# A change to a kernel

A Trainium2 kernel in Tile. Each change is traced through the code before it is run; then its result is given, and at the end why.

## The inputs

From the reference program:

~~~python
D_MODEL = 1024
BATCH = 1
SEQ = 512
DEPTH = 2
HEAD_DIM = 64
MIX_WIDTH = D_MODEL
A_HEADS = 4
DIFF_QK_DIM = HEAD_DIM // 2
DIFF_V_DIM = HEAD_DIM
B_HEADS = 6
C_HEADS = 6
DILATED_PATTERNS = ((128, 1), (512, 4), (2048, 16))
Q_BLOCK = 128
ROPE_THETA = 10000.0
D_FF = 2816
CONV_WIDTH = 3
NORM_EPS = 1e-6
SUBLN_EPS = 1e-5
FORGET_BIAS_INIT = 4.0
A_Q = A_HEADS * 2 * DIFF_QK_DIM
A_K = A_HEADS * 2 * DIFF_QK_DIM
A_V = A_HEADS * DIFF_V_DIM
B_W = B_HEADS * HEAD_DIM
C_W = C_HEADS * HEAD_DIM
IN_COLS = A_Q + A_K + A_V + 3 * B_W + 3 * C_W + C_HEADS
kernel_name = 'hybrid_diff_dilated_fox_block'
_drawn_inputs = setup_inputs
def setup_inputs(seed: int = 0) -> dict:
    key = jax.random.key(seed)
    ks = jax.random.split(key, 18)
    f32 = jnp.float32
    n = jax.random.normal
    return {
        'x': n(ks[0], (BATCH, SEQ, D_MODEL), f32),
        'c': n(ks[1], (BATCH, D_MODEL), f32),
        'w_mod': n(ks[2], (DEPTH, D_MODEL, 6 * D_MODEL), f32) * (0.5 * D_MODEL ** -0.5),
        'b_mod': n(ks[3], (DEPTH, 6 * D_MODEL), f32) * 0.02,
        'g_attn': 1.0 + 0.02 * n(ks[4], (DEPTH, D_MODEL), f32),
        'w_in': n(ks[5], (DEPTH, D_MODEL, IN_COLS), f32) * D_MODEL ** -0.5,
        'diff_lambda': n(ks[6], (DEPTH, 4, DIFF_QK_DIM), f32) * 0.1,
        'subln_g': 1.0 + 0.02 * n(ks[7], (DEPTH, DIFF_V_DIM), f32),
        'forget_bias': FORGET_BIAS_INIT + 0.5 * n(ks[8], (DEPTH, C_HEADS), f32),
        'w_out': n(ks[9], (DEPTH, MIX_WIDTH, D_MODEL), f32) * MIX_WIDTH ** -0.5,
        'g_mlp': 1.0 + 0.02 * n(ks[10], (DEPTH, D_MODEL), f32),
        'w_up': n(ks[11], (DEPTH, D_MODEL, 2 * D_FF), f32) * D_MODEL ** -0.5,
        'conv_w': n(ks[12], (DEPTH, CONV_WIDTH, D_FF), f32) * CONV_WIDTH ** -0.5,
        'conv_b': n(ks[13], (DEPTH, D_FF), f32) * 0.02,
        'w_down': n(ks[14], (DEPTH, D_FF, D_MODEL), f32) * D_FF ** -0.5,
        'g_final': 1.0 + 0.02 * n(ks[15], (D_MODEL,), f32),
    }
def setup_inputs(seed=0):
    import zlib
    import numpy as np
    out = dict(_drawn_inputs(seed))
    spreads = {}
    factors = {'g_attn': 8.0,
     'diff_lambda': 8.0,
     'subln_g': 8.0,
     'forget_bias': 3.026,
     'g_mlp': 6.97,
     'conv_b': 8.0,
     'g_final': 2.853}
    for name, (base, spread) in spreads.items():
        noise = np.random.default_rng([zlib.crc32(name.encode()), seed]).standard_normal(out[name].shape)
        drawn = base * np.exp(spread * noise) if base else spread * noise
        out[name] = jnp.asarray(drawn.astype(out[name].dtype))
    for name, factor in factors.items():
        out[name] = (out[name] * factor).astype(out[name].dtype)
    return out
~~~

## The kernel

This version passes the check below. Parts that the changes do not touch are left out, as marked.

~~~python
import math
from contextlib import ExitStack
import concourse.bass as bass
import concourse.tile as tile
from concourse import mybir
from concourse._compat import with_exitstack
F32 = mybir.dt.float32
F32R = mybir.dt.float32r
AF = mybir.ActivationFunctionType
ALU = mybir.AluOpType
AX = mybir.AxisListType
SEQ = 512
DM = 1024
DEPTH = 2
DFF = 2816
KC = DM // 128
FC = DFF // 128
NCONST = 1408
VZ = 262
ORDER = [(k, "AABBBCCC".index(k) + int(n)) for k, n in "B0 B1 A0 C0 A1 C1 B2 C2".split()]
QKB = 14
C_CM, C_BM, C_ID, C_TRI, C_BLK = 0, 512, 1024, 1152, 1280
# ... lines 23 to 48 left out
):
    nc = tc.nc
    PS = bass.MemoryType.PSUM
    V, A, T, G = nc.vector, nc.scalar, nc.tensor, nc.gpsimd
    const = ctx.enter_context(tc.tile_pool(name="const", bufs=1))
    xp = ctx.enter_context(tc.tile_pool(name="xp", bufs=1))
    hs = ctx.enter_context(tc.tile_pool(name="hs", bufs=28))
    rawp = ctx.enter_context(tc.tile_pool(name="rawp", bufs=3))
    wp = ctx.enter_context(tc.tile_pool(name="wp", bufs=2))
    mrp = ctx.enter_context(tc.tile_pool(name="mrp", bufs=2))
    tp = ctx.enter_context(tc.tile_pool(name="tp", bufs=4))
    sp = ctx.enter_context(tc.tile_pool(name="sp", bufs=1))
    sm = ctx.enter_context(tc.tile_pool(name="sm", bufs=8))
    mm = ctx.enter_context(tc.tile_pool(name="mm", bufs=3, space=PS))
    ps_s = ctx.enter_context(tc.tile_pool(name="ps_s", bufs=2, space=PS))
    ps_t = ctx.enter_context(tc.tile_pool(name="ps_t", bufs=2, space=PS))
    ps_o = ctx.enter_context(tc.tile_pool(name="ps_o", bufs=1, space=PS))
    def tmp(name, tag):
        if tag == "rp":
            return rpp[0].tile([128, SEQ], F32, tag=tag, name=name, bufs=4)
        return tp.tile([128, SEQ], F32, tag=tag, name=name, bufs=4)
    rpp = [None]
    ropep = [None]
    aux = []
    def tick():
        for g in list(aux):
            if next(g, StopIteration) is StopIteration:
                aux.remove(g)
    def drain(gens):
        while any(g in aux for g in gens):
            tick()
    cst = const.tile([128, NCONST], F32, name="cst")
    ident = cst[:, C_ID:C_ID + 128]
    tri = cst[:, C_TRI:C_TRI + 128]
    ones = const.tile([128, 128], F32, name="ones")
    blk = cst[:, C_BLK:C_BLK + 128]
    scb = const.tile([128, 1024], F32, name="scb")
    eps = const.tile([128, 2], F32, name="eps")
    x = xp.tile([128, KC, SEQ], F32, name="x")
    gA = const.tile([128, DEPTH, KC], F32, name="gA")
    gM = const.tile([128, DEPTH, KC], F32, name="gM")
    gF = const.tile([128, KC], F32, name="gF")
    bm = const.tile([128, DEPTH, 48], F32, name="bm")
    cw = const.tile([128, DEPTH, 3, FC], F32, name="cw")
    cb = const.tile([128, DEPTH, FC], F32, name="cb")
    sg = const.tile([128, DEPTH], F32, name="sg")
    fb = const.tile([128, DEPTH, 6], F32, name="fb")
    lpt = []
    modc = const.tile([128, DEPTH, 48], F32, name="modc")
    scl = const.tile([128, DEPTH, 2, KC], F32, name="scl")
    nlam = const.tile([128, DEPTH], F32, name="nlam")
    plan = []
    for l in range(DEPTH):
        def qkv(idx, at="wp"):
            p = ORDER[idx][1]
            return [(wqk[l, 2 * p], 1024, at), (wqk[l, 2 * p + 1], 1024, at)]
        plan += qkv(0, "pt") + [(wvz[l, 0], 4 * VZ, "wp"), (wvz[l, 1], 4 * VZ, "wp")]
        for idx in range(8):
            if idx < 7:
                plan += qkv(idx + 1)
            if idx < 6:
                plan += [(wv[l, idx // 2, idx % 2], 1024, "wp")]
        nout = 5
        for m in range(nout):
            plan += [(wout[l, m], 896, "wp")]
        plan += [(woutl[l], 1024, "pt")]
        for m in range(nout, 8):
            plan += [(wout[l, m], 896, "wp" if m < 7 else "pt")]
        for c in range(FC):
            if c in SCH:
                plan += [((wup[l, 2 * c + 1], wup[l, 2 * c]), f, "st") for f in range(7)]
            else:
                plan += [(wup[l, j], 1024, "wx" if j == 2 else "wp") for j in (2 * c, 2 * c + 1)]
        for m in range(KC):
            for b in range(0, FC, 8):
                n = min(8, FC - b)
                plan += [(wdown[l, m, :, 128 * b:128 * (b + n)], 128 * n, "wp" if m < 7 else "hs" if n == 8 else "wx")]
    class Weights:
        def __init__(self):
            self.raw, self.w = {}, {}
            self.nd = self.nh = self.nl = self.nu = 0
            self.pt = None
            self.loads, self.live, self.sums, self.tags, self.wx = [], set(), {}, {}, None
            for i, (src, n, at) in enumerate(plan):
                if at != "st":
                    self.loads.append((i, src, n))
                elif n == 0:
                    self.loads += [(i, s, 1024) for s in src]
        def dma(self, upto):
            while self.nd < len(self.loads) and self.loads[self.nd][0] < upto:
                i, src, n = self.loads[self.nd]
                old = self.nd - 3
                if old in self.live and "st" in (plan[i][2], plan[self.loads[old][0]][2]):
                    return
                t = rawp.tile([128, 4 * VZ], F32, tag="raw", name="raww")
                nc.sync.dma_start(out=t[:, 0:n], in_=src)
                self.raw.setdefault(i, []).append((self.nd, t))
                self.live.add(self.nd)
                self.nd += 1
        def form(self, i):
            f = plan[i][1]
            if f == 0:
                self.dma(i + 1)
            (nu, up), (ng, gate) = self.raw[i - f]
            a11, a12, a21, a22 = gate[:, 0:512], gate[:, 512:1024], up[:, 0:512], up[:, 512:1024]
            s = self.sums
            def add(name, a, b):
                s[name] = tmp(name, "ev")
                V.tensor_tensor(out=s[name], in0=a, in1=b, op=ALU.add)
            if f == 1:
                add("s3", a11, a21)
            elif f == 2:
                add("s1", a21, a22)
                add("s2", s["s1"], a11)
            elif f == 6:
                add("s4", a12, s["s2"])
            src = (lambda: a11, lambda: s["s3"], lambda: s["s2"], lambda: a22, lambda: s["s1"], lambda: a12,
                   lambda: s["s4"])[f]()
            tag = min(("wx", "whi", "wlo"), key=self.held().count)
            if tag == "wx":
                t = self.wx.tile([128, 1024], F32R, tag="wx", name="wst", bufs=2)
            else:
                t = wp.tile([128, 4 * VZ], F32R, tag=tag, name="wst")
            self.tags[i] = (tag,)
            A.activation(out=t[:, 0:512], in_=src, func=AF.Copy)
            V.tensor_tensor(out=t[:, 512:1024], in0=src, in1=t[:, 0:512].bitcast(F32), op=ALU.subtract)
# ... lines 175 to 180 left out
        def hi(self, upto):
            while self.nh < min(upto, len(plan)):
# ... lines 183 to 188 left out
                self.dma(i + 1)
                if at == "pt" and self.pt is None:
                    return
                res = []
# ... lines 193 to 197 left out
                else:
                    if at == "wp":
                        h = wp.tile([128, 4 * VZ], F32R, tag="whi", name="whi")
                        lo = wp.tile([128, 4 * VZ], F32R, tag="wlo", name="wlo")
                    elif at == "wx":
                        h, lo = (self.wx.tile([128, 1024], F32R, tag="wx", name="wxd", bufs=2) for _ in range(2))
                    else:
                        t = self.pt.tile([128, 2, 1024], F32R, tag="vv", name="wv", bufs=2)
# ... lines 206 to 215 left out
                if self.nh <= i:
                    return
                if plan[i][2] == "st":
                    self.nl += 1
                    continue
                n, raw = self.raw.pop(i)[0]
                self.live.discard(n)
                for c, m, h, lo in self.w[i]:
                    V.tensor_tensor(out=lo[:, 0:m], in0=raw[:, c:c + m], in1=h[:, 0:m].bitcast(F32), op=ALU.subtract)
                self.nl += 1
        def use(self):
            i = self.nu
            self.lo(i + 1)
            self.nu += 1
            res = self.w.pop(i)
            if plan[i][2] == "st":
                return res
            def cols(c0, c1):
                for c, m, h, lo in res:
                    if c <= c0 < c + m:
                        return h[:, c0 - c:c1 - c], lo[:, c0 - c:c1 - c]
            return cols
        def held(self):
            res = []
            for i in range(self.nu - 2, self.nh):
                if i == self.nu - 2 and plan[i][2] != "st":
                    continue
                res += self.tags.get(i, {"wp": ("whi", "wlo"), "wx": ("wx", "wx")}.get(plan[i][2], ()))
            return res
        def step(self):
            i = self.nh
            if i >= len(plan) or self.nl < i:
                return False
            held = self.held()
            if plan[i][2] == "st":
                return min(held.count(t) for t in ("wx", "whi", "wlo")) < 2
            return plan[i][2] == "wp" and held.count("whi") < 2 and held.count("wlo") < 2
        def pump(self, q):
            if any(p[2] == "st" for p in plan[self.nu - 2:self.nu + 3]):
                if q == 0:
                    self.dma(self.nu + 9)
                elif q in (1, 2) and self.step():
                    self.lo(self.nh + 1)
                return
            if q == 0:
                self.dma(self.nu + 2)
            elif q == 1:
                self.hi(self.nu + 1)
            elif q == 2:
                self.lo(self.nu + 1)
    W = Weights()
    def mod_load(l, ci, q=nc.sync):
        raw = mrp.tile([128, 1024], F32, tag="raw", name="rawm")
        q.dma_start(out=raw, in_=wmod[l, ci])
        return raw
    def mod_gen2(units):
        raws = [mod_load(*u, G) for u in units[:2]]
        for _ in range(4):
            yield
        for n, (l, u) in enumerate(units):
            g = mod_stream(l, u, raws[n])
            for i in range(MODY):
                with tc.high_priority(offset=-200), tc.issue_after(anchor[0]):
                    next(g, None)
                    if i == 2 and n + 2 < len(units):
                        raws.append(mod_load(*units[n + 2], G))
                yield
    def mod_stream(l, ci, raw=None):
        part, m = divmod(ci, 8)
        if raw is None:
            raw = mod_load(l, ci)
            yield
        dst = modc[:, l, ci:ci + 1]
        V.tensor_tensor_reduce(out=raw, in0=raw, in1=scb, scale=1.0, scalar=bm[:, l, ci:ci + 1],
                               op0=ALU.mult, op1=ALU.add, accum_out=dst)
        yield
        yield
        yield
        if m < 7:
            return
        c = slice(8 * part, 8 * part + 8)
        if part in (1, 4):
            g = gA if part == 1 else gM
            V.scalar_tensor_tensor(out=scl[:, l, part // 4, :], in0=modc[:, l, c], scalar=1.0,
                                   in1=g[:, l, :], op0=ALU.add, op1=ALU.mult)
    def mod_gen(units, off):
        for l, u in units:
            g = mod_stream(l, u)
            while True:
                with tc.high_priority(offset=-off), (tc.issue_after(anchor[0]) if anchor[0] else ExitStack()):
                    if next(g, StopIteration) is StopIteration:
                        break
                yield
    def split_gen(src, hi, lo):
        A.activation(out=hi, in_=src, func=AF.Copy)
        yield
        V.tensor_tensor(out=lo, in0=src, in1=hi.bitcast(F32), op=ALU.subtract)
        yield
    def pair_tiles(pool, tag, name):
        hi = pool.tile([128, SEQ], F32R, tag=tag, name=name + "h")
        lo = pool.tile([128, SEQ], F32R, tag=tag, name=name + "l")
        return hi, lo
    def mm3(ps, w, rhs, first, last, c=slice(0, SEQ), lo_last=False):
        T.matmul(ps[:, c], w[0], rhs[0][:, c], start=first, stop=False, skip_group_check=True)
        if lo_last:
            T.matmul(ps[:, c], w[1], rhs[0][:, c], start=False, stop=False, skip_group_check=True)
            T.matmul(ps[:, c], w[0], rhs[1][:, c], start=False, stop=last, skip_group_check=True)
            return
        T.matmul(ps[:, c], w[0], rhs[1][:, c], start=False, stop=False, skip_group_check=True)
        T.matmul(ps[:, c], w[1], rhs[0][:, c], start=False, stop=last, skip_group_check=True)
    def feat_q(ps, w, act, first=True, last=True, k0=0):
        n = len(act)
        for k in range(n):
            mm3(ps, w(128 * (k0 + k), 128 * (k0 + k) + 128), act[k], first and k == 0, last and k == n - 1)
            W.pump(k)
            yield
    ss = {}
    anchor = [None, None]
    gate = [None]
    last_silu = [None]
    H0, H1 = slice(0, 64), slice(64, 128)
    HALVES = (slice(0, SEQ // 2), slice(SEQ // 2, SEQ))
    ALL = slice(0, SEQ)
    def sq_add(k, c=ALL):
        if k == 0:
            ss["acc"] = tmp("sqacc", "e")
            A.activation(out=ss["acc"], in_=x[:, k, :], func=AF.Square)
        else:
            sq = tmp("sq", "ev")
            A.activation(out=sq[:, c], in_=x[:, k, c], func=AF.Square)
            V.tensor_tensor(out=ss["acc"][:, c], in0=ss["acc"][:, c], in1=sq[:, c], op=ALU.add)
    def rstd_part(r, c=ALL, ps=None, load=True):
        if ps is None:
            ps = ps_t.tile([128, SEQ], F32, tag="pt", name="ssps")
            T.matmul(ps[:, c], ones, ss["acc"][:, c], start=True, stop=True)
        if c.start == 0 and load:
            with tc.issue_after(last_silu[0]):
                ss["pre"] = A.preload_act_table_set("natural_log_exp_and_others").ins
        with tc.issue_after(ss["pre"]):
            A.activation(out=r[:, c], in_=ps[:, c], func=AF.Ln, bias=eps[:, 0:1], scale=1.0 / DM)
        A.activation(out=r[:, c], in_=r[:, c], func=AF.Exp, scale=-0.5)
    def h_part(h, l, which, k, r, c=ALL, ps=False):
        if len(h) == k:
            h.append(pair_tiles(hs, "hs", "h"))
        hi, lo = h[k]
        t = (mm, ps_t)[k % 2].tile([128, SEQ], F32, tag=("mm", "pt")[k % 2], name="ht") if ps else tmp("ht", "e")
        sh = modc[:, l, 24 * which + k:24 * which + k + 1]
        V.scalar_tensor_tensor(out=t[:, c], in0=x[:, k, c], scalar=scl[:, l, which, k:k + 1], in1=r[:, c],
                               op0=ALU.mult, op1=ALU.mult)
        anchor[1] = A.activation(out=hi[:, c], in_=t[:, c], func=AF.Identity, bias=sh, scale=1.0).ins
        anchor[0] = V.scalar_tensor_tensor(out=lo[:, c], in0=t[:, c], scalar=sh, in1=hi[:, c].bitcast(F32),
                                           op0=ALU.add, op1=ALU.subtract).ins
    def norm_start(l, which, n):
        h, r = [], tmp("rstd", "e")
        rstd_part(r, HALVES[0], load=(which == 0))
        for k in range(n):
            h_part(h, l, which, k, r, HALVES[0])
        return h, r
    def gated_add(l, part, m, ps, c=ALL):
        g = modc[:, l, 8 * part + m:8 * part + m + 1]
        ins = V.scalar_tensor_tensor(out=x[:, m, c], in0=ps[:, c], scalar=g, in1=x[:, m, c], op0=ALU.mult, op1=ALU.add).ins
        sq_add(m, c)
        gate[0] = ins
    class Init:
        pass
    def load_rope(kind):
        t = ropep[0].tile([128, 2, SEQ], F32, tag="rope", name="rope")
        nc.sync.dma_start(out=t, in_=rope["AB".index(kind)].rearrange("c p t -> p c t"))
        return t
    def attn_init(l, unit=None, ps0=None, nst=None):
        st = Init()
        h, r = nst or ([], ps_o.tile([128, SEQ], F32, tag="o", name="rstd"))
        st.h = h
        n0 = len(h)
        st.qps = [ps_s.tile([128, SEQ], F32, tag="s", name="qkps") for _ in range(2)]
        ws = []
        def q_part(k, c):
            first, last = k == 0, k == KC - 1
            for j in range(2):
                mm3(st.qps[j], ws[j](128 * k, 128 * k + 128), h[k], first, last, c, unit is None and c is HALVES[1])
        for half, c in enumerate(HALVES if unit is None else (ALL,)):
            if half or nst is None:
                rstd_part(r, c, ps0)
            for k in range(KC):
# ... lines 400 to 405 left out
                q_part(k, c)
                if half == 1 and k in (1, 3, 5):
                    W.pump(k // 2)
        return st
    def prep():
        lp = lpt[0]
        for l in range(DEPTH):
            lam_init = 0.8 - 0.6 * math.exp(-0.3 * l)
            V.tensor_scalar(out=sg[:, l:l + 1], in0=sg[:, l:l + 1], scalar1=1.0 - lam_init, scalar2=None, op0=ALU.mult)
            pr = sm.tile([128, 2, 32], F32, tag="lam", name="pr", bufs=1)
            V.tensor_tensor(out=pr, in0=lp[:, l, 0::2, :], in1=lp[:, l, 1::2, :], op=ALU.mult)
            sd = sm.tile([128, 2], F32, tag="lam2", name="sd", bufs=1)
# ... lines 418 to 422 left out
    def layer_attn(l, ap, mods, st, rt0):
# ... lines 424 to 428 left out
        def v_post(q, cols):
            vv = vvs[q]
            for t in range(2):
                src = [cols(2 * t + b).rearrange("p (h d) -> p h d", h=4) for b in range(2)]
                for b in range(2):
                    A.activation(out=vv[:, 2 * t + b, :, 0:64], in_=src[b], func=AF.Copy)
                yield
                for b in range(2):
                    V.tensor_tensor(out=vv[:, 2 * t + b, :, 64:128], in0=src[b],
                                    in1=vv[:, 2 * t + b, :, 0:64].bitcast(F32), op=ALU.subtract)
                yield
        vps = {}
        z = sm.tile([128, 4, 6], F32, tag="z0", name="z", bufs=1)
        def v_half(q, half):
            nb, n = (1, VZ) if q == 0 else (2, 256)
            if half == 0:
                pools = {"m": (mm, "mm"), "t": (ps_t, "pt"), "o": (ps_o, "o")}
                vps[q] = [pools[c][0].tile([128, SEQ], F32, tag=pools[c][1], name="vps")
# ... lines 447 to 449 left out
            for j in range(4):
                k = 4 * half + j
                wc = w(n * j, n * j + n)
                for tb in range(4):
                    b = slice(128 * tb, 128 * tb + 128)
                    d = pss[tb // nb][:, 256 * (tb % nb):256 * (tb % nb) + n]
                    go = k == 0 and tb % nb == 0
                    en = k == KC - 1
                    T.matmul(d, h[k][0][:, b], wc[0], start=go, stop=False, skip_group_check=True)
# ... lines 459 to 462 left out
            if half == 1:
# ... lines 464 to 466 left out
                vvs[q] = ap.tile([128, 4, 4, 128], F32R, tag="vv", name="vv", bufs=2)
                aux.append(v_post(q, lambda tb: pss[tb // nb][:, 256 * (tb % nb):256 * (tb % nb) + 256]))
        def stack_gen(src, side, res, pair=None):
            R = (H0, H1)
            def sub(out, h):
                V.tensor_tensor(out=out, in0=src[R[h]], in1=res[h][R[h]].bitcast(F32), op=ALU.subtract)
            for h in range(2):
# ... lines 474 to 483 left out
                if dup is not None:
                    A.activation(out=dup, in_=src[R[h]], func=AF.Copy)
                if side == 1 and pair is None:
                    A.activation(out=res[2 + h][R[1 - h]], in_=res[2 + h][R[h]].bitcast(F32), func=AF.Copy)
                yield
# ... lines 489 to 495 left out
        def qk_post(idx, side, ps, kind):
            n = 2 + 2 * side if kind == "B" else 4
            res = [ap.tile([128, SEQ], F32R, tag="qk", name="qk", bufs=QKB) for _ in range(n)]
# ... lines 499 to 530 left out
        def rope_tile(kind):
            if kind not in rt:
                rt.clear()
                rt[kind] = load_rope(kind)
            return rt[kind]
        qkdone = set()
        def done(idx):
            return (idx, 0) in qkdone and (idx, 1) in qkdone
        def qk_chunk(idx, side):
            ps = mm.tile([128, SEQ], F32, tag="mm", name="qkps")
            yield from feat_q(ps, W.use(), h)
            g = qk_post(idx, side, ps, ORDER[idx][0])
            next(g)
            aux.append(g)
        def after(g):
            while True:
                with tc.issue_after(anchor[0]), tc.issue_after(anchor[1]):
                    if next(g, StopIteration) is StopIteration:
                        return
                yield
        def fz_post():
            def small(tag, shape=(128, 4, 6), dt=F32):
                return sm.tile(list(shape), dt, tag=tag, name=tag, bufs=1)
# ... lines 554 to 575 left out
            pf = ps_t.tile([128, SEQ], F32, tag="pt", name="pf")
# ... lines 577 to 599 left out
            pa = ps_t.tile([128, SEQ], F32, tag="pt", name="pa")
            for tb in range(4):
                T.transpose(pa[0:48, 128 * tb:128 * tb + 128], au[:, tb].rearrange("p s h c -> p (s h c)"), ident)
            aT = ap.tile([48, SEQ], F32R, tag="aug", name="aT", bufs=1)
# ... lines 604 to 608 left out
        def out_part(m):
            ops[m] = mm.tile([128, SEQ], F32, tag="mm", name="ops") if m < 3 else ps_s.tile([128, SEQ], F32, tag="s", name="ops")
            w = W.use()
            for k in range(7):
                while o[k] is None:
                    tick()
                mm3(ops[m], w(128 * k, 128 * k + 128), o[k], k == 0, False)
                W.pump(k)
                yield
# ... lines 618 to 628 left out
        def fill(idx, share):
            f = fills[idx]
            f[2] += share * f[1]
            n = 0
            while f[0] and f[2] > 0.3:
                if next(f[0][0], StopIteration) is StopIteration:
                    f[0].pop(0)
# ... lines 636 to 647 left out
        def emit_S(b):
# ... lines 649 to 652 left out
            if kind != "A":
                s = ps_s.tile([128, SEQ], F32, tag="s", name="s")
# ... lines 655 to 662 left out
            for mp in range(2):
                s = ps_s.tile([128, SEQ], F32, tag="s", name="s")
# ... lines 665 to 667 left out
        def emit_max(b):
# ... lines 669 to 673 left out
            for s in S.pop(b):
                e = tmp("e", "e")
                nm = sm.tile([128, 1], F32, tag="nm", name="nm")
# ... lines 677 to 680 left out
        def emit_exp(b):
            idx, kind, hh, i = blocks[b]
            n = 128 * (i + 1)
            if hh == 0 and i == 0:
                dens[idx] = sm.tile([128, 4, 2], F32, tag="dens", name="dens", bufs=3)
            res = []
            for mp, (e, nm) in enumerate(E[b]):
                den = sm.tile([128, 1], F32, tag="den", name="den") if mp else dens[idx][:, i, hh:hh + 1]
                anchor[1] = A.activation(out=e[:, 0:n], in_=e[:, 0:n], func=AF.Exp, bias=nm, scale=-1.0, accum_out=den).ins
                res.append((e, den))
            E[b] = res
        dens = {}
        def emit_norm(b):
            idx, kind, hh, i = blocks[b]
            n = 128 * (i + 1)
            e0, den0 = E[b][0]
            if kind == "A":
                e1, den1 = E[b][1]
                rd = sm.tile([128, 1], F32, tag="rd", name="rd")
                V.reciprocal(out=rd, in_=den1)
                V.scalar_tensor_tensor(out=rd, in0=rd, scalar=nlam[:, l:l + 1], in1=den0, op0=ALU.mult, op1=ALU.mult)
                V.scalar_tensor_tensor(out=e0[:, 0:n], in0=e1[:, 0:n], scalar=rd, in1=e0[:, 0:n],
                                       op0=ALU.mult, op1=ALU.add)
            E[b] = e0
        def emit_T(b):
# ... lines 706 to 709 left out
            else:
                pt = ps_t.tile([128, SEQ], F32, tag="pt", name="pt")
# ... lines 712 to 714 left out
            if i % 2 == 0:
                n = (384, 1024)[i // 2]
                pts["cur"] = tuple(ap.tile([128, n], F32R, tag="%s%d" % (t, i), name=t, bufs=1) for t in ("pth", "ptl"))
            pts[b] = (pt,) + pts["cur"]
        def pt_views(b):
            i = blocks[b][3]
            pt, pth, ptl = pts[b]
            if i < 2:
                return pt[:, 0:384], pth, ptl
            n = i + 1
            c = slice(128 * (i % 2), 128 * (i % 2) + 128)
            v = [t.rearrange("p (j q) -> p j q", q=256)[:, 0:n, c] for t in (pth, ptl)]
            return pt[:, 0:128 * n].rearrange("p (j q) -> p j q", q=128), v[0], v[1]
        def emit_hi(b):
            if blocks[b][3]:
                p3, dh, dl = pt_views(b)
                A.activation(out=dh, in_=p3, func=AF.Copy)
        def emit_lo(b):
            if blocks[b][3]:
                p3, dh, dl = pt_views(b)
                V.tensor_tensor(out=dl, in0=p3, in1=dh.bitcast(F32), op=ALU.subtract)
        def emit_PV(b):
# ... lines 737 to 742 left out
            if half == 0:
                po_t["cur"] = ps_o.tile([128, SEQ], F32, tag="o", name="po")
# ... lines 745 to 757 left out
            if half == 1:
                aux.append(head_post(idx, kind, hh, po))
        def head_post(idx, kind, hh, po):
            yield
# ... lines 762 to 778 left out
            pr = ps_t.tile([128, SEQ], F32, tag="pt", name="pr")
# ... lines 780 to 784 left out
            if kind == "A":
# ... lines 786 to 788 left out
                ps = ps_t.tile([128, SEQ], F32, tag="pt", name="sbps")
# ... lines 790 to 801 left out
        for side in range(2):
            g = qk_post(0, side, st.qps[side], ORDER[0][0])
            next(g)
            aux.append(g)
        modg = mod_gen(mods, 0)
        if l == 0:
# ... lines 808 to 815 left out
        def running(name):
            return any(g.__name__ == name for g in aux)
        def ready(b):
            idx, kind, hh, i = blocks[b]
            if hh or i:
                return
            while (idx, 1) not in qks:
                fill(idx - 1, 0.1)
            while not done(idx):
                tick()
# ... lines 826 to 828 left out
        for b in range(nb + lag):
            idx = blocks[min(b, nb - 1)][0]
            while idx and fills[idx - 1][0]:
                fill(idx - 1, 1.0)
            p = b - lag
            if l == 0 and b == 6:
                lpt.append(mrp.tile([128, 1024], F32, tag="raw", name="lp")[:, 0:256].rearrange(
                    "p (l j d) -> p l j d", l=DEPTH, j=4))
                nc.sync.dma_start(out=lpt[0], in_=lamp)
            if l == 0 and b == 10:
                with tc.issue_after(anchor[0]), tc.issue_after(anchor[1]):
                    prep()
            if b == 3:
                aux.append(after(fz_post()))
            if p >= 0:
                emit_T(p)
# ... lines 845 to 863 left out
            if b >= ms:
                for _ in range(int((b - ms + 1) * mr) - int((b - ms) * mr)):
                    next(modg, None)
        aux.append(modg)
        for idx in range(8):
            while fills[idx][0]:
                fill(idx, 1.0)
        while any(g.__name__ == "head_post" for g in aux):
            tick()
        wl = W.use()
        def finish(m, c=ALL):
            mm3(ops[m], wl(128 * m, 128 * m + 128), o[7], False, True, c)
            gated_add(l, 2, m, ops[m], c)
# ... lines 877 to 885 left out
        for half, c in enumerate(HALVES):
            for j, m in enumerate((6, 7)):
                if half == 0:
                    ops[m] = mm.tile([128, SEQ], F32, tag="mm", name="ops")
# ... lines 890 to 895 left out
            if half == 0:
                while any(g.__name__.startswith("mod_gen") for g in aux):
                    tick()
                nst = norm_start(l, 1, 5)
        W.pump(2)
        W.pt = None
        return nst
    def layer_mlp(l, mp, nst):
        h, r = nst
        n0 = len(h)
        ms = []
        def post(c, pg, pu_box):
            y = tmp("y", "e")
            A.activation(out=y, in_=pg, func=AF.Identity, bias=cb[:, l, c:c + 1], scale=cw[:, l, 2, c:c + 1])
            yield
            V.scalar_tensor_tensor(out=y[:, 1:SEQ], in0=pg[:, 0:SEQ - 1], scalar=cw[:, l, 1, c:c + 1], in1=y[:, 1:SEQ],
                                   op0=ALU.mult, op1=ALU.add)
            yield
            V.scalar_tensor_tensor(out=y[:, 2:SEQ], in0=pg[:, 0:SEQ - 2], scalar=cw[:, l, 0, c:c + 1], in1=y[:, 2:SEQ],
                                   op0=ALU.mult, op1=ALU.add)
            yield
            yield
            yield
            last_silu[0] = A.activation(out=y, in_=y, func=AF.Silu).ins
            yield
            while not pu_box:
                yield
            anchor[0] = V.tensor_tensor(out=y, in0=y, in1=pu_box[0], op=ALU.mult).ins
            yield
            res = pair_tiles(hs, "hs", "m") if c < 6 or c == FC - 1 else pair_tiles(mp, "m", "m")
            yield from split_gen(y, *res)
            ms[c] = res
        pg = mm.tile([128, SEQ], F32, tag="mm", name="pg")
        pu = mm.tile([128, SEQ], F32, tag="mm", name="pu")
        wg, wu = W.use(), W.use()
        for half, c in enumerate(HALVES):
            if half:
                rstd_part(r, c, load=False)
            for k in range(KC):
                if half or k >= n0:
                    h_part(h, l, 1, k, r, c)
                mm3(pg, wg(128 * k, 128 * k + 128), h[k], k == 0, k == KC - 1, c, half == 1)
                tick()
            for k in range(KC):
                mm3(pu, wu(128 * k, 128 * k + 128), h[k], k == 0, k == KC - 1, c)
                if half:
                    W.pump(k)
        LO, HI = HALVES
        tf = []
        def tforms():
            for kp in range(KC // 2):
                a, b = h[kp], h[kp + KC // 2]
                f = []
                for hi, lo in (a, b):
                    f.append(tmp("hf", "ev"))
                    V.tensor_tensor(out=f[-1], in0=hi.bitcast(F32), in1=lo.bitcast(F32), op=ALU.add)
                    yield
                    yield
                    yield
                td, te = tmp("td", "ev"), tmp("te", "ev")
                for out, p, q, op in ((td[:, LO], f[0][:, LO], f[0][:, HI], ALU.subtract),
                                      (td[:, HI], f[0][:, HI], f[1][:, HI], ALU.subtract),
                                      (te[:, LO], td[:, HI], f[0][:, LO], ALU.subtract),
                                      (te[:, HI], f[1][:, LO], te[:, LO], ALU.add)):
                    V.tensor_tensor(out=out, in0=p, in1=q, op=op)
                    yield
                res = []
                for t in (td, te):
                    hi, lo = pair_tiles(mp, "m", "t")
                    yield from split_gen(t, hi, lo)
                    yield
                    res += [(hi[:, LO], lo[:, LO]), (hi[:, HI], lo[:, HI])]
                tf.append(res)
        def seven(c):
            pg = mm.tile([128, SEQ], F32, tag="mm", name="pg")
            pu = ps_s.tile([128, SEQ], F32, tag="s", name="pu")
            def prod(d, rhs, start=False):
                w = W.use()
                for k in range(KC // 2):
                    hi, lo = w[:, 128 * k:128 * k + 128], w[:, 512 + 128 * k:640 + 128 * k]
                    rh, rl = rhs(k)
                    T.matmul(d, hi, rh, start=start and k == 0, stop=False, skip_group_check=True)
                    T.matmul(d, hi, rl, start=False, stop=False, skip_group_check=True)
                    T.matmul(d, lo, rh, start=False, stop=k == KC // 2 - 1, skip_group_check=True)
                    W.pump(k)
                    if k % 2:
                        tick()
            def plain(half, cc):
                return lambda k: tuple(t[:, cc] for t in h[k + half * KC // 2])
            def tform(j):
                return lambda k: tf[k][j]
            k1, k2 = tmp("k1", "e"), tmp("k2", "e")
            prod(pg[:, HI], plain(0, LO), True)
            with tc.high_priority(offset=150):
                A.activation(out=k1[:, LO], in_=pg[:, HI], func=AF.Copy)
            prod(pu[:, LO], tform(1), True)
            with tc.high_priority(offset=150):
                A.activation(out=k1[:, HI], in_=pu[:, LO], func=AF.Copy)
            prod(pg[:, HI], tform(2))
            with tc.high_priority(offset=150):
                A.activation(out=k2[:, LO], in_=pg[:, HI], func=AF.Copy)
            prod(pu[:, LO], tform(3))
            with tc.high_priority(offset=150):
                V.tensor_tensor(out=pu[:, LO], in0=pu[:, LO], in1=k2[:, LO], op=ALU.subtract)
            prod(pg[:, HI], tform(0))
            with tc.high_priority(offset=150):
                V.tensor_tensor(out=pu[:, HI], in0=k1[:, HI], in1=pg[:, HI], op=ALU.subtract)
            prod(pg[:, LO], plain(1, LO))
            V.tensor_tensor(out=pg[:, LO], in0=pg[:, LO], in1=k1[:, LO], op=ALU.add)
            prod(pg[:, HI], plain(1, HI))
            g = post(c, pg, [pu])
            next(g)
            aux.append(g)
        for c in range(FC):
            ms.append(None)
            box = []
            if l == 0 and c == max(SCH):
                aux.append(mod_gen2([(0, u) for u in range(40, 48)] + [(1, u) for u in range(48)]))
            if c in SCH:
                while any(g.__name__ == "tforms" for g in aux):
                    tick()
                seven(c)
                continue
            if c == 0:
                g = post(c, pg, box)
                next(g)
                aux.append(g)
                box.append(pu)
                aux.append(tforms())
                continue
            pg = mm.tile([128, SEQ], F32, tag="mm", name="pg")
            for _ in feat_q(pg, W.use(), h):
                tick()
            g = post(c, pg, box)
            next(g)
            aux.append(g)
            pu = mm.tile([128, SEQ], F32, tag="mm", name="pu")
            for _ in feat_q(pu, W.use(), h):
                tick()
            box.append(pu)
        for m in range(KC - 1):
            ps = mm.tile([128, SEQ], F32, tag="mm", name="dps")
            for b in range(0, FC, 8):
                n = min(8, FC - b)
                w = W.use()
                if b + n == FC:
                    while any(g.__name__ == "post" for g in aux):
                        tick()
                for _ in feat_q(ps, w, ms[b:b + n], first=(b == 0), last=(b + n == FC)):
                    tick()
            gated_add(l, 5, m, ps)
        ps = mm.tile([128, SEQ], F32, tag="mm", name="dps")
        ws = [W.use() for _ in range(3)]
        for half, c in enumerate(HALVES):
            for k in range(FC):
                j = k % 8
                mm3(ps, ws[k // 8](128 * j, 128 * j + 128), ms[k], k == 0, k == FC - 1, c)
                if half == 0 and k in (8, 12, 16):
                    W.pump((8, 12, 16).index(k))
                tick()
            gated_add(l, 5, KC - 1, ps, c)
            if half == 0:
                while any(g.__name__.startswith("mod_gen") for g in aux):
                    tick()
                if l + 1 < DEPTH:
                    nst = norm_start(l + 1, 0, 2)
            if l + 1 == DEPTH:
                final(c)
        return nst
    def final(c):
        if c.start == 0:
            ss["rf"] = tmp("rstd", "e")
        r = ss["rf"]
        rstd_part(r, c)
        for k in range(KC):
            A.activation(out=x[:, k, c], in_=x[:, k, c], func=AF.Copy, scale=gF[:, k:k + 1])
        for k in range(0, KC, 2):
            xk = x[:, k:k + 2, c]
            V.tensor_tensor(out=xk, in0=xk, in1=r[:, c].unsqueeze(1).to_broadcast([128, 2, SEQ // 2]), op=ALU.mult)
            (nc.sync, A)[k // 2 % 2].dma_start(out=out[:, k:k + 2, c], in_=xk)
    with ExitStack():
        V.memset(ones, 1.0)
        V.memset(eps[:, 0:1], 1e-6)
        V.memset(eps[:, 1:2], 1e-5)
        for t, a in ((bm, bmod), (gA, gattn)):
            G.dma_start(out=t, in_=a)
        ropes = ExitStack()
        ropep[0] = ropes.enter_context(tc.tile_pool(name="rope0", bufs=1))
        with tc.tile_pool(name="start", bufs=1) as stp:
# ... lines 1085 to 1089 left out
            for q in range(2):
                cps = mm.tile([128, SEQ], F32, tag="mm", name="cps")
# ... lines 1092 to 1097 left out
            def mu_load(u):
                mus[u] = stp.tile([128, 2, 1024], F32, tag="mu", name="mu", bufs=6)
                for j in (1, 0):
                    src = wmod[0, 8 * j + u]
                    last_load[0] = nc.sync.dma_start(out=mus[u][:, j, :], in_=src).ins
# ... lines 1103 to 1106 left out
                    W.dma(W.nd + 1)
                else:
                    k = int(op[1])
                    nc.sync.dma_start(out=x[:, k:k + 2, :], in_=xT[:, k:k + 2, :])
            ps0 = ps_t.tile([128, SEQ], F32, tag="pt", name="ssps")
            for k in range(KC):
                sq = tmp("sq", "ev")
                A.activation(out=sq, in_=x[:, k, :], func=AF.Square)
                if k % 2 == 0:
                    sq0 = sq
                    continue
                V.tensor_tensor(out=sq, in0=sq, in1=sq0, op=ALU.add)
                T.matmul(ps0, ones, sq, start=(k == 1), stop=(k == KC - 1))
            W.lo(2)
            def unit(m):
                for j in (1, 0):
                    ci = 8 * j + m
                    mu, dst, bias = mus[m][:, j, :], modc[:, 0, ci:ci + 1], bm[:, 0, ci:ci + 1]
                    if (m, j) in POOL_COLS:
                        G.tensor_tensor(out=mu, in0=mu, in1=scb, op=ALU.mult)
                        A.activation(out=mu, in_=mu, func=AF.Copy, accum_out=dst)
                        V.tensor_scalar(out=dst, in0=dst, scalar1=bias, scalar2=None, op0=ALU.add)
                    else:
                        mp = sm.tile([128, 1], F32, tag="mp", name="mp")
                        for q in range(2):
                            mq = mu[:, 512 * q:512 * q + 512]
                            V.tensor_tensor_reduce(out=mq, in0=mq, in1=scp[q], scale=1.0, scalar=mp if q else bias,
                                                   op0=ALU.mult, op1=ALU.add, accum_out=dst if q else mp)
                    if j == 1:
                        V.tensor_scalar(out=scl[:, 0, 0, m:m + 1], in0=modc[:, 0, ci:ci + 1], scalar1=1.0,
                                        scalar2=gA[:, 0, m:m + 1], op0=ALU.add, op1=ALU.mult)
            rt0 = load_rope(ORDER[0][0])
            st = attn_init(0, unit, ps0)
            W.pt = None
            with tc.issue_after(last_load[0]):
                for t, a in ((fb, fbias), (cst, consts), (sg, sublng), (gM, gmlp), (gF, gfin), (cw, convw),
                             (cb, convb)):
                    nc.sync.dma_start(out=t, in_=a)
        for l in range(DEPTH):
            if l:
                ropep[0] = ropes.enter_context(tc.tile_pool(name="rope%d" % l, bufs=1))
            with ropes, tc.tile_pool(name="attn%d" % l, bufs=8) as ap:
                rpp[0] = ap
                W.pt = ap
                if l:
                    st = attn_init(l, nst=nst)
                    rt0 = load_rope(ORDER[0][0])
                nst = layer_attn(l, ap, [(0, u) for u in range(16, 40)] if l == 0 else [], st, rt0)
            with tc.tile_pool(name="mlp%d" % l, bufs=30) as mp:
                while any(g.__name__.startswith("mod_gen") for g in aux):
                    tick()
                anchor[0] = gate[0]
                W.wx = mp
                nst = layer_mlp(l, mp, nst)
                while aux:
                    tick()
SCH = (5, 6, 8, 9, 11, 12, 13)
MODY = 6
STARTUP = "m0 x0 x2 x4 x6 w w m1 m2 m3 m4 m5 m6 m7 w w".split()
POOL_COLS = [(int(u[0]), int(u[1])) for u in "10 20 30 40 50 60 70 61".split()]
def _constants(np):
    P = np.arange(128)
    d = P[:, None] - (np.arange(512)[None, :] - 384)
    cm = np.where(d >= 0, 0.0, -1e30)
    mult = ((d >= 0) & (d <= 128)).astype(np.int64) + ((d >= 0) & (d % 4 == 0)) + ((d >= 0) & (d % 16 == 0))
    bmk = np.where(mult > 0, 8.0 * np.log(np.maximum(mult, 1)), -1e30)
    ident = np.eye(128)
    tri = (P[:, None] <= P[None, :]).astype(np.float64)
    blk = (P[:, None] // 64 == P[None, :] // 64).astype(np.float64)
    consts = np.concatenate([cm, bmk, ident, tri, blk], axis=1).astype(np.float32)
    rope = np.zeros((2, 2, 128, SEQ), np.float32)
    for w, dim in ((0, 32), (1, 64)):
        ex = np.arange(0, dim, 2, dtype=np.float32) / np.float32(dim)
        inv = np.float32(1.0) / (np.float32(10000.0) ** ex).astype(np.float32)
        ang = np.arange(SEQ, dtype=np.float32)[:, None] * inv[None, :].astype(np.float32)
        cos, sin = np.cos(ang).astype(np.float32), np.sin(ang).astype(np.float32)
        for p in range(128):
            r = (p % dim) // 2
            rope[w, 0, p] = cos[:, r]
            rope[w, 1, p] = -sin[:, r] if p % 2 == 0 else sin[:, r]
    return consts, rope
def _layout(np, inp):
    f = {k: np.asarray(v) for k, v in inp.items()}
    L = DEPTH
    def col(a, n):
        return np.ascontiguousarray(a.reshape(a.shape[:-1] + (n, 128)).swapaxes(-1, -2))
    def kp(w):
        return w.reshape(w.shape[0], w.shape[1] // 128, 128, w.shape[2]).transpose(0, 2, 1, 3)
    a = {}
    a["xT"] = np.ascontiguousarray(f["x"][0].T.reshape(KC, 128, SEQ).transpose(1, 0, 2))
    a["cT"] = np.ascontiguousarray(f["c"])
    a["wmod"] = np.ascontiguousarray(f["w_mod"].transpose(0, 2, 1)).reshape(L, 48, 128, DM)
    a["bmod"] = np.ascontiguousarray(f["b_mod"].reshape(L, 48, 128).transpose(2, 0, 1))
    a["gattn"] = np.ascontiguousarray(f["g_attn"].reshape(L, KC, 128).transpose(2, 0, 1))
    a["gmlp"] = np.ascontiguousarray(f["g_mlp"].reshape(L, KC, 128).transpose(2, 0, 1))
    a["gfin"] = col(f["g_final"], KC)
    w = f["w_in"]
    vbase = {"A": 512, "B": 1536 - 256, "C": 2688 - 640}
    v = np.concatenate([w[:, :, vbase[kd] + 128 * p:vbase[kd] + 128 * p + 128] for kd, p in ORDER], axis=2)
    v = v.reshape(L, 2, 4, 128, 4, 256)
    v = v.transpose(0, 4, 1, 3, 2, 5)
    a["wv"] = np.ascontiguousarray(v[:, 1:]).reshape(L, 3, 2, 128, 1024)
    fz = w[:, :, 3072:3078].reshape(L, 2, 4, 128, 6).transpose(0, 1, 3, 2, 4)
    a["wvz"] = np.concatenate([v[:, 0], fz], axis=4).reshape(L, 2, 128, 4 * VZ)
    chunks = []
    for base_q, base_k, n, hd in ((0, 256, 2, 32), (768, 1152, 3, 64), (1920, 2304, 3, 0)):
        cols = np.arange(128)
        if hd:
            cols = cols.reshape(128 // hd, 2, hd // 2).transpose(0, 2, 1).reshape(-1)
        for p in range(n):
            for b in (base_q, base_k):
                chunks.append(kp(w[:, :, b + 128 * p + cols]))
    a["wqk"] = np.ascontiguousarray(np.stack(chunks, axis=1)).reshape(L, 16, 128, 1024)
    a["lamp"] = np.ascontiguousarray(np.broadcast_to(f["diff_lambda"], (128,) + f["diff_lambda"].shape))
    a["sublng"] = np.ascontiguousarray(np.concatenate([f["subln_g"], f["subln_g"]], axis=1).T)
    a["fbias"] = np.ascontiguousarray(np.broadcast_to(f["forget_bias"], (128,) + f["forget_bias"].shape))
    def outch(wt):
        k = kp(wt)
        n = wt.shape[2] // 128
        k = k.reshape(L, 128, k.shape[2], n, 128).transpose(0, 3, 1, 2, 4)
        return np.ascontiguousarray(k).reshape(L, n, 128, -1)
# ... lines 1228 to 1238 left out
def kernel(**inputs):
# ... lines 1240 to 1246 left out
    for name, a in _layout(_np, inputs).items():
        arrays[f"in_{name}_dram"] = a
        args.append(nc.dram_tensor(f"in_{name}_dram", a.shape, _mybir.dt.from_np(a.dtype), kind="ExternalInput").ap())
    args.append(nc.dram_tensor("out_0_dram", (128, KC, SEQ), _mybir.dt.float32, kind="ExternalOutput").ap())
# ... lines 1251 to 1256 left out
~~~

## The check

Each version is built for the chip and then run in the instruction-level simulator with its race detector on. The run must end, and the outputs must be finite and agree with the reference within bounds. A version can fail by a data race, a semaphore race, a deadlock, NaN or inf, wrong values, a read of memory that it has not written, or a refusal by the build. The simulator fills memory that was never written with NaN and refuses most reads of bytes that still belong to an earlier tile. Tile gives a tile its slot at its first write; tiles of one tag take their slots in the order in which the code first writes them, while other ready work may be reordered; a deadlock over slots is found when the kernel is built. The race detector takes semaphore waits and drains, with what follows from them, as order. Queue order serves between TensorE's matmuls and transposes, except in the row-tile case below; on another engine it does not order a compute instruction's write after an earlier compute instruction's read, whatever the distance. It also counts as data races, when nothing orders them, two engines on one PSUM bank and 32-partition quadrant, reads included; two matmuls from different row tiles of one tiling mode into one bank and quadrant; and two Pool instructions in which different Q7 cores both read or both write the same 16 partitions, the cores being counted from each operand's start partition. A wait on an engine's compute instruction covers its earlier compute instructions. Most reads of SBUF or PSUM bytes last written under another tensor's name are refused, padding included.

## Change 1, to the kernel above

~~~diff
--- before.py
+++ after.py
@@ -115,7 +115,7 @@
         for m in range(nout, 8):
             plan += [(wout[l, m], 896, "wp" if m < 7 else "pt")]
         for c in range(FC):
-            if c in SCH:
+            if c in SCH[l]:
                 plan += [((wup[l, 2 * c + 1], wup[l, 2 * c]), f, "st") for f in range(7)]
             else:
                 plan += [(wup[l, j], 1024, "wx" if j == 2 else "wp") for j in (2 * c, 2 * c + 1)]
@@ -269,7 +269,7 @@
         q.dma_start(out=raw, in_=wmod[l, ci])
         return raw
     def mod_gen2(units):
-        raws = [mod_load(*u, G) for u in units[:2]]
+        raws = [mod_load(*u) for u in units[:2]]
         for _ in range(4):
             yield
         for n, (l, u) in enumerate(units):
@@ -278,7 +278,7 @@
                 with tc.high_priority(offset=-200), tc.issue_after(anchor[0]):
                     next(g, None)
                     if i == 2 and n + 2 < len(units):
-                        raws.append(mod_load(*units[n + 2], G))
+                        raws.append(mod_load(*units[n + 2]))
                 yield
     def mod_stream(l, ci, raw=None):
         part, m = divmod(ci, 8)
@@ -1009,9 +1009,9 @@
         for c in range(FC):
             ms.append(None)
             box = []
-            if l == 0 and c == max(SCH):
+            if l == 0 and c == 0:
                 aux.append(mod_gen2([(0, u) for u in range(40, 48)] + [(1, u) for u in range(48)]))
-            if c in SCH:
+            if c in SCH[l]:
                 while any(g.__name__ == "tforms" for g in aux):
                     tick()
                 seven(c)
@@ -1021,7 +1021,8 @@
                 next(g)
                 aux.append(g)
                 box.append(pu)
-                aux.append(tforms())
+                if SCH[l]:
+                    aux.append(tforms())
                 continue
             pg = mm.tile([128, SEQ], F32, tag="mm", name="pg")
             for _ in feat_q(pg, W.use(), h):
@@ -1160,8 +1161,8 @@
                 nst = layer_mlp(l, mp, nst)
                 while aux:
                     tick()
-SCH = (5, 6, 8, 9, 11, 12, 13)
-MODY = 6
+SCH = ((), (5, 6, 8, 9, 11, 12, 13))
+MODY = 8
 STARTUP = "m0 x0 x2 x4 x6 w w m1 m2 m3 m4 m5 m6 m7 w w".split()
 POOL_COLS = [(int(u[0]), int(u[1])) for u in "10 20 30 40 50 60 70 61".split()]
 def _constants(np):
~~~

### Trace

1. The diff, hunk by hunk.
 - Plan loop: `if c in SCH[l]` selects "st" entries per layer (pool wp tags whi/wlo, tag wx, rawp "raw").
 - `mod_gen2`, first two loads: the issuing queue goes from `G` to the default `nc.sync`; mrp tag "raw", 2 slots.
 - `mod_gen2`, later loads: the same move to sync.
 - Main loop of `layer_mlp`: mod_gen2 is appended at `c == 0` instead of c = 13; the `seven` branch tests `SCH[l]`.
 - `tforms()` is appended only if `SCH[l]` is non-empty (mp tag "m", tp tag "ev").
 - Constants: SCH becomes `((), (5, 6, 8, 9, 11, 12, 13))`; MODY goes from 6 to 8.

2. Do plan and use still match? Layer 0, `SCH[0] = ()`: each c adds two entries j = 2c, 2c+1, so 44 entries for the 22 chunks. The consumer takes `wg, wu = W.use(), W.use()` before the loop for c = 0, then two `W.use()` for each of c = 1..21: 44. Gate is j = 2c and is used first for pg. Layer 1: the seven listed c add 7 entries each, and `seven` calls `prod` seven times with one `W.use()` each. The f order 0..6 meets the same prod order as before. Indices agree for both layers. In the printed lines SCH has no other reader; the unprinted lines cannot be checked for one.

3. Does layer 0 without "st" entries strain the weight slots? `pump` looks at `plan[self.nu - 2:self.nu + 3]`; with no "st" there it takes `dma(nu + 2)`, `hi(nu + 1)`, `lo(nu + 1)`. Chunk 7 of layer 0: pg uses entry i and its pump forms i+1 into the second whi/wlo slot; two are live, bufs=2. This is the path that c = 2..4 and c = 14..21 already took. In `dma` the early return needs "st" in one of the two entries, so it cannot fire in layer 0. Tag wx in layer 0 holds only the j == 2 pair (h, lo) and, far later, the last wdown pair: 2 slots, with the first pair dead after c = 1. Before c = 5 in layer 1 the neighbours in plan are the same entries as before, and `loads` indices shift uniformly, so `nd - 3` compares the same pairs. Closed on those lines.

4. Slots of mp and hs in layer 0. Post tiles of c = 6..20 go to mp "m": 15 pairs = 30 tiles, bufs=30. The t tiles (4 × 2 pairs = 16) are now absent, so each m tile has its own slot. hs: h is 16 tiles, c = 0..5 gives 12, total 28 of 28; c = 21 takes two more, which reuse h slots. Its pair is written after the gate product of c = 21; the generator waits `while not pu_box`, and the box is filled only after the last feat_q of c = 21, the last reader of layer 0's h. So the released slots precede the write in code order. The layer needs no more bytes than before.

5. PSUM in the plain path: mm has 3 slots. pg(c), pu(c), pg(c+1) fill them; pu(c+1) needs pg(c). post emits its first pg read at `next(g)` and the two shifted reads within the next two or three ticks, and pu(c) takes eight ticks, so all reads of pg(c) are in code before pu(c+1) is first written. pg(c+2) needs pu(c): its read is the `op=ALU.mult` that follows `box.append(pu)`, emitted on the first ticks of pg(c+1). Since `tick` advances every generator once, the additional mod_gen2 does not hold post back. Bank reuse is ordered by Tile's dependencies.

6. Does mod_gen2 still produce values before their readers? First tick: two loads, then four yields. Unit n runs MODY = 8 steps: i = 0 emits the tensor_tensor_reduce, i = 1 and 2 pass yields, i = 3 ends the stream (for m = 7 with part 1 or 4 it writes scl); i = 4..7 call `next(g, None)` on an ended generator, harmless. Units 40..47 need about 4 + 64 = 68 ticks; c = 1..21 give 21 × 16 = 336, so modc[:,0,40:48] is written in code long before the first `gated_add(l, 5, m, ps)`. All 56 units need 4 + 448 = 452 ticks; the down loop adds 7 × 22 = 154, for 490. The `while any(... "mod_gen")` loop before `norm_start(l + 1, 0, 2)` covers any remainder. scl[:,1,0] comes with unit (1,15), before that point.

7. Are the inputs of the earlier TTRs ready? bm, gA, gM and scb are const tiles; bm and gA are loaded on G at startup, gM on sync with the `last_load` group; Tile tracks each read on the write. modc[:,1,:] and scl[:,1,:] have no layer 0 reader, so early writes clobber nothing. `anchor[0]` cannot be None: it is set to `gate[0]` before layer_mlp and afterwards by h_part and post, all V instructions.

8. Moving loads to sync: could they deadlock with weight loads? raws[n+2] is first written at i = 2 of unit n, after that unit's TTR in code, and takes its slot (2 slots: n, n+1). The sync load waits on that TTR; weight loads queued behind it are delayed. The TTR needs its own load, issued earlier, and an anchor earlier in code. A cycle would need the TTR to depend on a weight load queued behind the mod load. issue_after adds an edge only to a V instruction already traced, whose own weights were loaded by earlier instructions; the scheduler places an instruction after what it depends on, so a queue order following that schedule is acyclic. Reordering by offset=-200 pushes the mod loads later rather than earlier. `mod_gen` in layer 0's attention already issues mrp "raw" loads on sync under similar anchors.

9. Is the sync DMA legal and ordered? It is a plain fp32 copy, [128, 1024], no cast or accumulate, so HWDGE may issue it. The Trainium skill's DMA page says that completion is known only from the full semaphore count and not from queue position; Tile generates that wait for the TTR, and the reused slot's WAR wait on the issuing queue. No order is assumed from the queue itself.

10. Is tforms needed anywhere in layer 0? tf is read only in `tform(j)` within `seven`, never called there. In layer 1 tforms is appended at c = 0, and the wait before the first `seven` (c = 5) drains it, as before. Layer 0's products become direct three-term sums, with less cancellation than the seven-product form, so the values should move towards the reference.

11. Weighing. No fault was found. The riskiest new access is the mod load on sync sharing the weight queue and reusing mrp slots; it closes on `raws.append(mod_load(*units[n + 2]))` coming after the TTR of unit n in code, with Tile's release wait. The remaining doubt is a scheduling deadlock over slots. Forecast: the version passes.

Verdict before the run: it passes the check (chance of passing: 90 in 100).

### Result

The version passed the check. It also gave the right result on a Trainium2 chip.

## Why change 1 passed

A near version deadlocked:

~~~text
DeadlockException: Deadlock detected!
Tile rawm_5115 (needed by I-5116, InstDMACopy from kernel.py::269) is waiting for a slot of tag 'raw' of pool 'mrp' (bufs=2); all of that tag's slots are held by rawm_5049, rawm_5051.
Tile s2_3899 (needed by I-3900, InstTensorTensor from kernel.py::157) is waiting for a slot of tag 'ev' of pool 'tp' (bufs=4); all of that tag's slots are held by hf_3859, hf_3867, s1_3897, td_3880.
Tile raww_4031 (needed by I-4032, InstDMACopy from kernel.py::144) is waiting for a slot of tag 'raw' of pool 'rawp' (bufs=3); all of that tag's slots are held by raww_3825, raww_3878, raww_3961.
[cut]
~~~

From that version to this one (the hunks that bear on the fault; 3 others are left out):

~~~diff
--- before.py
+++ after.py
@@ -116,5 +116,5 @@
             plan += [(wout[l, m], 896, "wp" if m < 7 else "pt")]
         for c in range(FC):
-            if c in SCH:
+            if c in SCH[l]:
                 plan += [((wup[l, 2 * c + 1], wup[l, 2 * c]), f, "st") for f in range(7)]
             else:
@@ -952,4 +952,5 @@
                     yield
                     yield
+                    yield
                 td, te = tmp("td", "ev"), tmp("te", "ev")
                 for out, p, q, op in ((td[:, LO], f[0][:, LO], f[0][:, HI], ALU.subtract),
@@ -963,4 +964,5 @@
                     hi, lo = pair_tiles(mp, "m", "t")
                     yield from split_gen(t, hi, lo)
+                    yield
                     res += [(hi[:, LO], lo[:, LO]), (hi[:, HI], lo[:, HI])]
                 tf.append(res)
@@ -1020,5 +1022,6 @@
                 aux.append(g)
                 box.append(pu)
-                aux.append(tforms())
+                if SCH[l]:
+                    aux.append(tforms())
                 continue
             pg = mm.tile([128, SEQ], F32, tag="mm", name="pg")
@@ -1159,6 +1162,6 @@
                 while aux:
                     tick()
-SCH = (4, 5, 6, 8, 9, 10, 12, 13)
-MODY = 6
+SCH = ((), (5, 6, 8, 9, 11, 12, 13))
+MODY = 8
 STARTUP = "m0 x0 x2 x4 x6 w w m1 m2 m3 m4 m5 m6 m7 w w".split()
 POOL_COLS = [(int(u[0]), int(u[1])) for u in "10 20 30 40 50 60 70 61".split()]
~~~

The tightest place is tag "ev" of pool tp (`bufs=4`), shared by `tforms` (hf, td, te) and `form` (s1 to s4). From the message and the code: s2 found hf, hf, td and s1 in all four slots. The hf tiles are freed only by the `te` operations, which the code writes after s2 and which need an "ev" slot themselves.

The near version has 12 yields per kp and SCH starting at 4. During c = 3 (ticks 33 to 48) the pump writes s3 after tick 41 and s1, s2 after tick 42; kp = 3 occupies ticks 37 to 48 and first writes te on tick 43. This is likely layer 0, and the rawm and raww waits are likely downstream.

Here `SCH = ((), (5, ...` and `if SCH[l]:` keep layer 0 free of both users. In layer 1 a kp takes 16 yields, so kp = 3 covers ticks 49 to 64. te is written on ticks 57 and 58, s3 comes after 57, and s1, s2 after 58. Then td, te, s1 and s2 fill exactly four slots, and td and te are freed by splits already due in c = 4. The kernel before the change had this start and these yields too. The rule is the one the check states: tiles of one tag are first written, and so take their slots, in code order.

The trace in hindsight. The outcome was right, but the slot limit that broke the near version was never counted. Step 10 came closest: "the wait before the first `seven` (c = 5) drains it" is true, yet the pump forms f = 0 to 2 of chunk 5 during c = 4, before that wait. Steps 2, 5 and 6 recount correctly: 44 entries, 452 ticks needed, 490 available.

Step 8 is false in "pushes the mod loads later": the first two loads stand outside `tc.high_priority`. Its acyclic-schedule argument is a guess; the pass settles that no deadlock arises in this build. Step 10's "should move towards the reference" is not run as a comparison. Step 7's scb rests on left-out lines. Step 3 is false in "c = 2..4 and c = 14..21 already took": in the kernel before, the window `plan[self.nu - 2:self.nu + 3]` met "st" entries during pu of c = 3, all of c = 4 and pg of c = 14, so those took the other branch of `pump`; c = 2, pg of c = 3, pu of c = 14 and c = 15..21 took the plain one.

To carry over. When a change moves where ahead-of-use weight forming meets another generator sharing its tag, count tick by tick which tiles hold the slots at each first write, including forming done before the generator's drain loop.
